# A change to a kernel

A Trainium2 kernel in Tile. Each change is traced through the code before it is run; then its result is given, and at the end why.

## The inputs

From the reference program:

~~~python
D_MODEL = 1024
BATCH = 1
SEQ = 512
DEPTH = 1
DEC_BATCH = 8
DEC_SEQ = 16
PAST_LEN = 128
CHUNK = 64
QBLOCK = 128
ROPE_THETA = 10000.0
LN_EPS = 1e-5
GLA_HEADS = 4
GLA_DK = D_MODEL // 2 // GLA_HEADS
GLA_DV = D_MODEL // GLA_HEADS
GLA_GATE_RANK = 16
GLA_TAU = 16.0
DSA_HEADS = 8
DSA_KV_HEADS = 2
DSA_HEAD_DIM = D_MODEL // DSA_HEADS
IDX_HEADS = 8
IDX_DIM = 64
TOPK_MAX = 256
IDX_W_SCALE = (IDX_HEADS ** -0.5) * (IDX_DIM ** -0.5)
N_GROUPS = 4
EXPERTS_PER_GROUP = 4
N_EXPERTS = N_GROUPS * EXPERTS_PER_GROUP
D_EXPERT = 256
TOP_K_IN_GROUP = 2
ALPHA = (2 * DEPTH) ** 0.25
BETA = (8 * DEPTH) ** -0.25
_SPLIT_SIZES = (GLA_HEADS * GLA_DK, GLA_HEADS * GLA_DK, GLA_HEADS * GLA_DV, GLA_HEADS * GLA_DV, GLA_GATE_RANK,
                DSA_HEADS * DSA_HEAD_DIM, DSA_KV_HEADS * DSA_HEAD_DIM, DSA_KV_HEADS * DSA_HEAD_DIM,
                IDX_HEADS * IDX_DIM, IDX_DIM, IDX_HEADS, D_MODEL, D_MODEL)
D_IN_PROJ = sum(_SPLIT_SIZES)
~~~

The reference program's inputs, by name, type and shape:

~~~text
x_prompt: float32 [1, 512, 1024]
x_sample: float32 [8, 16, 1024]
state_gla: float32 [1, 8, 4, 128, 256]
cache_k: float32 [1, 8, 128, 2, 128]
cache_v: float32 [1, 8, 128, 2, 128]
cache_k_idx: float32 [1, 8, 128, 64]
w_in: float32 [1, 1024, 7256]
w_gla_gate_up: float32 [1, 16, 512]
b_gla_gate: float32 [1, 512]
gla_norm_g: float32 [1, 256]
gla_norm_b: float32 [1, 256]
w_branch_gla: float32 [1, 1024, 1024]
w_branch_dsa: float32 [1, 1024, 1024]
w_out: float32 [1, 1024, 1024]
ln1_g: float32 [1, 1024]
ln1_b: float32 [1, 1024]
w_router_group: float32 [1, 1024, 4]
b_router_group: float32 [1, 4]
w_router_expert: float32 [1, 4, 1024, 4]
b_router_expert: float32 [1, 4, 4]
w_expert_gate: float32 [1, 16, 1024, 256]
w_expert_up: float32 [1, 16, 1024, 256]
w_expert_down: float32 [1, 16, 256, 1024]
ln2_g: float32 [1, 1024]
ln2_b: float32 [1, 1024]
~~~

## The kernel

This version passes the check below. Parts that the changes do not touch are left out, as marked.

~~~python
import math
from contextlib import ExitStack
import numpy as np
import concourse.bass as bass
import concourse.tile as tile
from concourse import mybir
F32 = mybir.dt.float32
F32R = mybir.dt.float32r
I32 = mybir.dt.int32
U32 = mybir.dt.uint32
AF = mybir.ActivationFunctionType
ALU = mybir.AluOpType
AX = mybir.AxisListType
PSUM = bass.MemoryType.PSUM
P = 128
D = 1024
KC = 8
SEQ = 512
NSEQ = 8
TDEC = 16
T = 640
NT = 5
# ... lines 23 to 26 left out
PAST = 128
E = 16
DE = 256
EPS = 1e-5
ALPHA = 2.0 ** 0.25
# ... lines 32 to 36 left out
_UNITS = []
# ... lines 38 to 47 left out
UIDX = {n: i for i, n in enumerate(_UNITS)}
def _rope_tables(dim):
    half = dim // 2
    inv = np.power(np.float32(10000.0), -np.arange(half, dtype=np.float32) / np.float32(half)).astype(np.float32)
    pos = np.concatenate([np.arange(SEQ), np.tile(PAST + np.arange(TDEC), NSEQ)]).astype(np.float32)
    ang = (inv[:, None] * pos[None, :]).astype(np.float32)
    return np.cos(ang).astype(np.float32), np.sin(ang).astype(np.float32)
def _constants():
# ... lines 56 to 72 left out
    c["mask0"] = np.where((j < 64) & (i >= 64), NEG, 0.0)
    c["blk"] = np.where(j // 16 != i // 16, -2e38, 0.0)
    c["dmask"] = (j % 16 == i % 16) * np.float32(IDX_SCALE)
    c["hrep"] = (j == i // 16)
    q = np.arange(4)[None, :, None]
# ... lines 78 to 92 stand in the diff
    w_in = inp["w_in"][0]
    def fm(c):
        return c.reshape(KC, P, P).transpose(1, 0, 2).reshape(P, D)
    def tm(c, half):
        return c[half * 512:(half + 1) * 512].reshape(4, P, 256).transpose(1, 0, 2).reshape(P, D)
# ... lines 98 to 117 left out
    A = {}
# ... lines 119 to 140 left out
        A[g] = np.concatenate([c[n] for n in names], 1)
    return {k: np.ascontiguousarray(v, dtype=np.float32) for k, v in A.items()}
_OUTS = [(T, D), (H, P, DV), (NSEQ, H, P, DV), (P, 2, T), (T, 256), (IDXD, T)]
# ... lines 144 to 151 left out
class Body:
    def __init__(self, tc, A, O, dbg=None, stop=None):
        self.tc, self.nc, self.A, self.O = tc, tc.nc, A, O
        self.dbg = dbg or {}
        self.stop = stop
# ... lines 157 to 162 stand in the diff
        p = self.tc.tile_pool(name=name, bufs=bufs, **kw)
        self.stack.append(p)
        return p.__enter__(), p
    def close(self, p):
        self.stack.remove(p)
        p.__exit__(None, None, None)
    def dump(self, name, ap):
        if name in self.dbg:
            self.nc.sync.dma_start(self.dbg[name], ap)
    def pump(self, n=1):
        for _ in range(n):
# ... lines 174 to 180 left out
        for _ in range(n):
# ... lines 182 to 189 left out
    def consts(self, pool, group):
        names = dict(_CGROUPS)[group]
        c = _constants()
        width = sum(c[n].shape[1] for n in names)
        t = pool.tile([P, width], F32, name=f"c_{group}")
        self.nc.sync.dma_start(t, self.A[group])
        o, r = 0, {}
        for n in names:
            w = c[n].shape[1]
            r[n] = t[:, o:o + w]
            o += w
# ... lines 201 to 221 stand in the diff
        mm = self.nc.tensor.matmul
# ... lines 223 to 225 left out
    def fm(self, name, x, spans):
        hi, lo = self.load_w(name)
        xh, xl = x
        res = []
        for t0, n in spans:
            ps = self.pj.tile([P, 512], F32, tag="pj", name=f"pj_{name}_{t0}")[:, :n]
# ... lines 232 to 236 left out
    def tm(self, name, x):
        w = [self.load_w(name + "a")]
        w.append(self.load_w(name + "b"))
        xh, xl = x
        ps = None
        for t in range(NT):
            if t % 2 == 0:
                ps = self.pj.tile([P, 2, 256], F32, tag="pj", name=f"pj_{name}_{t}")
            o = ps[:, t % 2]
            for k in range(KC):
                hi, lo = w[k // 4]
# ... lines 248 to 253 left out
        self.nc.vector.tensor_tensor(lo, src, hi.bitcast(F32), op=ALU.subtract)
    def rsqrt(self, pool, var, n, tag):
        nc = self.nc
        v = pool.tile([P, n], F32, tag=tag + "v", name=tag + "v")
        y = pool.tile([P, n], F32, tag=tag + "y", name=tag + "y")
        u = pool.tile([P, n], F32, tag=tag + "u", name=tag + "u")
        nc.vector.tensor_scalar(v, var, EPS, None, op0=ALU.add)
        nc.vector.tensor_scalar(y.bitcast(I32), v.bitcast(I32), -0.5, float(0x5F3759DF), op0=ALU.mult, op1=ALU.add)
        for _ in range(3):
            nc.vector.scalar_tensor_tensor(u, y, -0.5, y, op0=ALU.mult, op1=ALU.mult)
            nc.vector.tensor_tensor(u, u, v, op=ALU.mult)
            nc.vector.scalar_tensor_tensor(y, u, 1.5, y, op0=ALU.add, op1=ALU.mult)
        return y
    def run(self):
        self.phases()
        while self.stack:
            self.close(self.stack[-1])
    def phases(self):
# ... lines 272 to 277 stand in the diff
        self.gp0, _gp0 = self.pool("gp0")
# ... lines 279 to 285 stand in the diff
        self.index_proj()
# ... lines 287 to 289 left out
        self.close(_ip)
        self.bg2 = [self.index_select()]
# ... lines 292 to 298 stand in the diff
        self.close(_gp0)
        self.kp, _kp = self.pool("kp", side="left")
# ... lines 301 to 306 left out
        _wp = self.open_w("wp2", "bd7", 2, 2, 1)
        ap, _ap = self.pool("ap")
        while self.bg2:
            self.pump2()
        self.attention(od, ap)
# ... lines 312 to 329 stand in the diff
        self.xh, self.xl = [], []
        for k in range(KC):
            raw = self.ip.tile([P, T], F32, tag="t25", name=f"xr{k}", bufs=9)
            nc.sync.dma_start(raw, self.A["xt"][:, k])
# ... lines 334 to 351 left out
    def small_block(self):
        nc, ip, gp0 = self.nc, self.ip, self.gp0
        self.gr = ip.tile([32, T], F32, name="gr")
# ... lines 355 to 359 left out
        for t0, n, ps in self.fm("small", self.x, [(0, 320), (320, 320)]):
# ... lines 361 to 379 left out
            z = self.at.tile([P, 512], F32, tag="at", name=f"z{t}")
# ... lines 381 to 391 left out
            b = self.at.tile([P, H, P], F32, tag="at", name=f"b{t}")
# ... lines 393 to 399 left out
        C = self.CI
        self.wq = wq = ip.tile([P, 3, IDXH], F32, name="wq")
        wps = self.at.tile([P, 512], F32, tag="at", name="wps")
# ... lines 403 to 408 left out
        wps2 = self.at.tile([P, 512], F32, tag="at", name="wps2")
# ... lines 410 to 422 left out
        self.mask = [self.C["mask0"]] + [self.cp.tile([P, (t + 1) * P], F32, name=f"acc{t}") for t in range(1, 4)]
        self.accs = self.cp.tile([P, 260], F32, name="accs")
    def index_proj(self):
# ... lines 426 to 428 left out
        for u in range(4):
# ... lines 430 to 432 left out
            for i in range(2):
# ... lines 434 to 436 left out
                st = [self.qss[x, :, h * TDEC:(h + 1) * TDEC] for x in (r, o)]
# ... lines 438 to 447 left out
                sc = self.at.tile([P, 512], F32, tag="at", name=f"sc{t}{h}")[:, :n]
# ... lines 449 to 459 left out
        sps = self.at.tile([P, 512], F32, tag="at", name="sps")[:, :256]
        for s in range(NSEQ):
            sc = self.at.tile([P, 512], F32, tag="at", name=f"ss{s}")[:, :256]
# ... lines 463 to 493 left out
    def gla_consts(self):
        nc, gp0 = self.nc, self.gp0
        self.gn = gp0.tile([P, 2, DV], F32, name="gn")
        for i, n in enumerate(("gng", "gnb")):
            a = self.A[n]
            nc.sync.dma_start(self.gn[:, i], bass.AP(tensor=a.tensor, offset=a.offset, ap=[[0, P], [1, DV]]))
        nc.vector.tensor_scalar(self.gn, self.gn, 0.5, None, op0=ALU.mult)
# ... lines 501 to 507 stand in the diff
        self.ogl = [self.op.tile([P, T], F32R, name=f"ogl{i}") for i in range(8)]
# ... lines 509 to 530 left out
        self.m1 = []
# ... lines 532 to 538 left out
        a = gp.tile([P, T], F32, tag="A", name=f"A{h}", bufs=1)
        self.Acur = a
        n8 = T // 8
        d = gp.tile([P, T], F32, tag="E", name=f"d{h}", bufs=2)
# ... lines 543 to 546 left out
        nc.scalar.activation(kk, d, AF.Exp, scale=-1.0)
# ... lines 548 to 552 left out
        pa = self.at.tile([P, 512], F32, tag="at", name=f"pa{h}")
        pb = self.at.tile([P, 512], F32, tag="at", name=f"pb{h}")[:, :P]
# ... lines 555 to 564 left out
            e = gp.tile([P, T], F32, tag="E", name=f"e{h}{s}", bufs=2)[:, :n]
# ... lines 566 to 577 left out
            pa = self.at.tile([P, 512], F32, tag="at", name=f"pa{h}{s}")
# ... lines 579 to 595 left out
                    pb = self.at.tile([P, 512], F32, tag="at", name=f"pb{h}{s}")[:, :P]
# ... lines 597 to 613 left out
        kd = gp.tile([P, T], F32, tag="E", name=f"kd{h}", bufs=2)
# ... lines 615 to 625 left out
        p0 = self.at.tile([P, 512], F32, tag="at", name=f"kp{h}")
        for t in range(4):
            nc.tensor.transpose(p0[:, t * P:(t + 1) * P], kd[:, t * P:(t + 1) * P], self.C["ident"])
        nc.scalar.copy(kt.rearrange("p a b -> p (a b)"), p0)
        p1 = self.at.tile([P, 512], F32, tag="at", name=f"kq{h}")[:, :P]
        nc.tensor.transpose(p1, kd[:, 512:], self.C["ident"])
# ... lines 632 to 635 left out
        mv = gp.tile([P, NT, 2], F32, tag="mv", name=f"mv{h}", bufs=2)
        pos = []
# ... lines 638 to 640 left out
            po = self.at.tile([P, 512], F32, tag="at", name=f"po{h}{t}")[:, :DV]
# ... lines 642 to 646 left out
                    pS = self.at.tile([P, 2, DV], F32, tag="at", name=f"pT{h}{p}")
# ... lines 648 to 663 left out
            st = gp.tile([P, 6], F32, tag="st", name=f"st{h}{t}", bufs=2)
# ... lines 665 to 668 left out
                pS = self.at.tile([P, 512], F32, tag="at", name=f"pS{h}{t}")[:, :DV]
# ... lines 670 to 685 left out
            pt = self.at.tile([P, 2, 2, P], F32, tag="at", name=f"pt{h}{t}")
# ... lines 687 to 692 left out
                    nc.tensor.transpose(pt[:, c, i], o[:, c * P:(c + 1) * P], self.C["ident"])
# ... lines 694 to 705 left out
        for t0, n, ps in self.fm(f"ga{u}", self.x, self.FULL):
# ... lines 707 to 717 left out
        for t0, n, ps in self.fm(f"bg{u}", (self.ogh, self.ogl), self.FULL):
# ... lines 719 to 722 left out
        C = self.C
# ... lines 724 to 735 left out
        for t, ps in self.tm("dv", self.x):
# ... lines 737 to 751 left out
    def attention(self, od, ap):
# ... lines 753 to 755 left out
        rs = ap.tile([P, 512], F32R, name="rs")
# ... lines 757 to 768 left out
    def att_prompt(self, ap, g, t):
# ... lines 770 to 775 left out
        mx = ap.tile([P, 4], F32, tag="mx", name=f"mx{g}{t}", bufs=2)
# ... lines 777 to 779 left out
            ps = self.pj.tile([P, 512], F32, tag="pj", name=f"lg{g}{t}{j}")[:, :n]
# ... lines 781 to 788 left out
        po = self.at.tile([P, 512], F32, tag="at", name=f"pv{g}{t}")
        for kb in range(t + 1):
            pt = self.at.tile([P, 512], F32, tag="at", name=f"ptr{g}{t}{kb}")
            for j in range(4):
                nc.tensor.transpose(pt[:, j * P:(j + 1) * P], pr[j][:, kb * P:(kb + 1) * P], self.C["ident"])
# ... lines 794 to 796 left out
            c = slice(g * P, (g + 1) * P)
            self.mm3(po, self.vdh[:, kb, c], self.vdl[:, kb, c], ph, pl, kb == 0, kb == t)
        pov = po.rearrange("p (j t) -> p j t", j=4)
# ... lines 800 to 807 stand in the diff
        nc.vector.tensor_copy(qs.rearrange("p (s j t) -> p s j t", s=NSEQ, j=4),
                              self.dq[:, 4 * g:4 * g + 4, 512:].rearrange("p j (s t) -> p s j t", t=TDEC))
        mx = ap.tile([P, 4], F32, tag="mx", name=f"mxs{g}", bufs=2)
        sm = ap.tile([P, 4], F32, tag="sm", name=f"sms{g}", bufs=2)
        pr = []
        for b in range(2):
            ps = self.pj.tile([P, 2, 256], F32, tag="pj", name=f"ls{g}{b}")
# ... lines 815 to 826 left out
            for i in range(2):
                p = 2 * b + i
                nc.scalar.activation(q[:, i], ps[:, i], AF.Exp, scale=QK_SCALE, bias=mx[:, p:p + 1],
                                     accum_out=sm[:, p:p + 1])
# ... lines 831 to 834 left out
        po = self.at.tile([P, 512], F32, tag="at", name=f"pvs{g}")
        pn = self.at.tile([P, 512], F32, tag="at", name=f"ptn{g}")
        for p in range(4):
            nc.tensor.transpose(pn[:, p * P:(p + 1) * P], pr[p // 2][:, p % 2, P:], self.C["ident"])
# ... lines 839 to 841 left out
        pp = self.at.tile([P, 512], F32, tag="at", name=f"ptp{g}")
        for p in range(4):
            nc.tensor.transpose(pp[:, p * P:(p + 1) * P], pr[p // 2][:, p % 2, 0:P], self.C["ident"])
# ... lines 845 to 854 left out
    def merge_dsa(self, sp):
# ... lines 856 to 858 left out
        for u in range(8):
            b, m = self.tb[u], self.m1[u]
# ... lines 861 to 866 stand in the diff
                nc.vector.tensor_tensor(m[:, sl], m[:, sl], b[:, sl], op=ALU.add)
# ... lines 868 to 899 stand in the diff
            nc.vector.scalar_tensor_tensor(self.h[t][:, sl], self.h[t][:, sl], ALPHA, ps, op0=ALU.mult, op1=ALU.add)
        for u in range(2):
            for t, ps in self.tm(f"wo{u}", x):
# ... lines 903 to 917 stand in the diff
        self.stack.append(dr)
# ... lines 919 to 941 stand in the diff
        nc.vector.tensor_scalar(self.w4, self.CM["iota"][:, 0:4], -1.0, 4.0, op0=ALU.mult, op1=ALU.add)
# ... lines 943 to 960 stand in the diff
                k = 4 * b + c
                nc.tensor.transpose(pt[:, c], h[:, k * P:(k + 1) * P], self.C["ident"])
            nc.scalar.copy(ht[:, 4 * b:4 * b + 4], pt)
# ... lines 964 to 1014 stand in the diff
        nc.tensor.matmul(pc, self.onesq, self.cum[:, NT], start=True, stop=True)
        w = rp.tile([P, 4, E], F32, name="ovw")
        cnt, nt, base, end = (w[:, i] for i in range(4))
        nc.vector.tensor_copy(cnt, pc)
        nc.vector.tensor_scalar(nt, cnt, 128.5, None, op0=ALU.is_gt)
        for m in range(2, 5):
            nc.vector.scalar_tensor_tensor(nt, cnt, 128.0 * m + 0.5, nt, op0=ALU.is_gt, op1=ALU.add)
        big = rp.tile([P, E, E], F32, name="ovb")
        io = self.CM["iota"]
        nc.vector.tensor_tensor(big, io[:, None, 0:E].to_broadcast([P, E, E]), io[:, 0:E, None].to_broadcast([P, E, E]),
                                op=ALU.is_lt)
        nc.vector.tensor_tensor(big, big, nt[:, None, :].to_broadcast([P, E, E]), op=ALU.mult)
        nc.vector.tensor_reduce(base, big, AX.X, ALU.add)
        nc.vector.tensor_tensor(end, base, nt, op=ALU.add)
        n = NT * 2
        v = rp.tile([P, 3, n], F32, name="ovv")
        pos = self.pos.rearrange("p t i -> p (t i)")
        nc.vector.tensor_tensor(big[:, 0:n], self.oh.rearrange("p t i e -> p (t i) e"),
                                base[:, None, :].to_broadcast([P, n, E]), op=ALU.mult)
        nc.vector.tensor_reduce(v[:, 0], big[:, 0:n], AX.X, ALU.add)
        nc.vector.scalar_tensor_tensor(v[:, 1], v[:, 0], 128.0, pos, op0=ALU.mult, op1=ALU.add)
        nc.vector.tensor_scalar(v[:, 2], pos, 127.5, 1e6, op0=ALU.is_lt, op1=ALU.mult)
        self.ov = rp.tile([P, n], I32, name="ovi")
        nc.vector.scalar_tensor_tensor(self.ov, v[:, 1], -128.0, v[:, 2], op0=ALU.add, op1=ALU.add)
        nc.vector.tensor_tensor(big[:, 0:self.NOV], end[:, None, :].to_broadcast([P, self.NOV, E]),
                                io[:, 0:self.NOV, None].to_broadcast([P, self.NOV, E]), op=ALU.is_le)
        ef = rp.tile([P, self.NOV + 1], F32, name="ef")
        nc.vector.tensor_reduce(ef[:, 0:self.NOV], big[:, 0:self.NOV], AX.X, ALU.add)
        nc.vector.tensor_scalar(ef[:, 0:self.NOV], ef[:, 0:self.NOV], float(E - 1), None, op0=ALU.min)
# ... lines 1044 to 1076 stand in the diff
                k = 4 * b + c
                nc.tensor.transpose(pt[:, c], x[:, k * P:(k + 1) * P], self.C["ident"])
            self.split(xh[:, 4 * b:4 * b + 4], xl[:, 4 * b:4 * b + 4], pt)
        gu = self.pj.tile([P, 512], F32, tag="pj", name="gu")
        for k in range(KC):
# ... lines 1082 to 1095 stand in the diff
            s = slice(n * 512, n * 512 + 512)
# ... lines 1097 to 1103 stand in the diff
            bounds_check=T - 1, oob_is_err=False)
    def scatter(self, y, idx):
        self.nc.gpsimd.indirect_dma_start(
            out=self.yd, out_offset=bass.IndirectOffsetOnAxis(ap=idx, axis=0), in_=y, in_offset=None,
# ... lines 1108 to 1142 stand in the diff
        with tc.If(n > 0):
            nc.sync.dma_start(self.ido.rearrange("(p e) o -> p (e o)", e=self.NOV), self.none[:, 0:self.NOV])
            for c in range(2 * NT):
                nc.gpsimd.indirect_dma_start(
                    out=self.ido, out_offset=bass.IndirectOffsetOnAxis(ap=self.ov[:, c:c + 1], axis=0),
                    in_=self.tok[:, c:c + 1], in_offset=None, bounds_check=self.NOV * P - 1, oob_is_err=False)
            with tc.For_i(0, n, 1) as j:
                e = nc.values_load(self.ei[0:1, bass.ds(j, 1)], engines=[mybir.EngineType.SP], min_val=0, max_val=E - 1)
# ... lines 1151 to 1160 stand in the diff
    from concourse.bass_utils import run_bass_kernel_spmd
    arrays = prep({k: np.asarray(v) for k, v in inputs.items()})
    nc = bacc.Bacc("TRN2", target_bir_lowering=False, num_devices=1)
    A = {n: nc.dram_tensor(f"in_{n}", a.shape, F32, kind="ExternalInput").ap() for n, a in arrays.items()}
    O = [nc.dram_tensor(f"out_{i}", s, F32, kind="ExternalOutput").ap() for i, s in enumerate(_OUTS)]
# ... lines 1166 to 1169 left out
~~~

## The check

Each version is built for the chip and then run in the instruction-level simulator with its race detector on. The run must end, and the outputs must be finite and agree with the reference within bounds. A version can fail by a data race, a semaphore race, a deadlock, NaN or inf, wrong values, a read of memory that it has not written, or a refusal by the build. The simulator fills memory that was never written with NaN and refuses most reads of bytes that still belong to an earlier tile. Tile gives a tile its slot at its first write; tiles of one tag take their slots in the order in which the code first writes them, while other ready work may be reordered; a deadlock over slots is found when the kernel is built.

## Change 1, to the kernel above

~~~diff
--- before.py
+++ after.py
@@ -78,15 +78,17 @@
     r = np.arange(P)[None, None, :]
     c["rsel"] = (np.arange(P)[:, None, None] == (2 * q + r // 64) * 16 + r % 16).reshape(P, 512)
     c["sut"] = (j < i)
-    c["iota"] = np.broadcast_to(np.arange(32)[None, :], (P, 32))
+    c["iota"] = np.broadcast_to(np.arange(P)[None, :], (P, P))
     c["tokv"] = 256 * (np.arange(10)[None, :] // 2) + np.arange(10)[None, :] % 2 + 2 * j
+    c["tile0"] = np.broadcast_to(P * np.arange(NT)[None, :], (P, NT))
     return {k: np.ascontiguousarray(v, dtype=np.float32) for k, v in c.items()}
 _CGROUPS = [
-    ("ca", ["ident", "cosd", "sind", "mask0", "even", "odd"]),
+    ("c0", ["ident"]),
+    ("ca", ["cosd", "sind", "mask0", "even", "odd"]),
     ("ci", ["cosi", "sini", "blk", "dmask", "hrep"]),
     ("cg", ["up", "us", "m8", "l8", "l16"]),
     ("cr", ["rsel"]),
-    ("cm", ["sut", "iota", "tokv"]),
+    ("cm", ["sut", "iota", "tokv", "tile0"]),
 ]
 def prep(inp):
     x = np.concatenate([inp["x_prompt"].reshape(SEQ, D), inp["x_sample"].reshape(P, D)])
@@ -157,6 +159,7 @@
         self.bg = []
         self.stack = []
         self.wtiles = {}
+        self.wsets = []
         self.wnext = 0
     def pool(self, name, side="right", bufs=1, space=None):
         kw = dict(space=space) if space else dict(side=side, reuse_waits="tile")
@@ -201,21 +204,26 @@
         return r
     def load_w(self, name):
         n = UIDX[name]
-        while self.wnext <= min(n + self.ahead, self.wend):
+        end = next(s[0] for s in self.wsets if n <= s[0])
+        self.ahead_w(min(n + self.ahead, end))
+        return self.wtiles.pop(n)
+    def open_w(self, pool, last, raw, bufs, ahead, side="right"):
+        p, h = self.pool(pool, side)
+        self.ahead = ahead
+        self.wsets.append((UIDX[last], p, raw, bufs))
+        return h
+    def ahead_w(self, n):
+        while self.wnext <= min(n, self.wsets[-1][0]):
             self.wtiles[self.wnext] = self._load_w(self.wnext)
             self.wnext += 1
-        return self.wtiles.pop(n)
-    def open_w(self, pool, last, raw, bufs, ahead):
-        self.wp, h = self.pool(pool)
-        self.wraw, self.wb, self.ahead, self.wend = raw, bufs, ahead, UIDX[last]
-        return h
     def _load_w(self, n):
         nc = self.nc
         name = _UNITS[n]
-        raw = self.wp.tile([P, D], F32, tag="wraw", name=f"wr_{name}", bufs=self.wraw)
+        _, wp, nraw, nw = next(s for s in self.wsets if n <= s[0])
+        raw = wp.tile([P, D], F32, tag="wraw", name=f"wr_{name}", bufs=nraw)
         nc.sync.dma_start(raw, self.A["w"][n])
-        hi = self.wp.tile([P, D], F32R, tag="whi", name=f"wh_{name}", bufs=self.wb)
-        lo = self.wp.tile([P, D], F32R, tag="wlo", name=f"wl_{name}", bufs=self.wb)
+        hi = wp.tile([P, D], F32R, tag="whi", name=f"wh_{name}", bufs=nw)
+        lo = wp.tile([P, D], F32R, tag="wlo", name=f"wl_{name}", bufs=nw)
         self.split(hi, lo, raw)
         return hi, lo
     def mm3(self, out, ah, al, bh, bl, start, stop):
@@ -272,6 +280,7 @@
         tc, nc, A = self.tc, self.nc, self.A
         self.pj, _pj = self.pool("pj", bufs=4, space=PSUM)
         self.at, _at = self.pool("at", bufs=4, space=PSUM)
+        self.c0, _c0 = self.pool("c0", side="left")
         self.cp, _cp = self.pool("cp", side="left")
         _wp = self.open_w("wp", "gb7", 2, 3, 2)
         self.xp, _xp = self.pool("xp")
@@ -279,7 +288,7 @@
         self.ip, _ip = self.pool("ip")
         self.load_x()
         self.CI = self.consts(self.ip, "ci")
-        self.C = self.consts(self.cp, "ca")
+        self.C = {**self.consts(self.c0, "c0"), **self.consts(self.cp, "ca")}
         self.CG = self.consts(self.gp0, "cg")
         self.small_block()
         self.index_init()
@@ -292,7 +301,6 @@
         self.gla()
         self.drain()
         self.close(self._gp)
-        self.hp, _hp = self.pool("hp", side="left")
         self.mp, _mp = self.pool("mp", side="left")
         self.merge_gla()
         self.close(self._op)
@@ -312,18 +320,17 @@
         self.close(_ap)
         self.close(_kp)
         sp, _sp = self.pool("sp", side="left")
+        _wl = self.open_w("wl", "wo3b", 2, 6, 1, side="left")
         self.merge_dsa(sp)
         self.close(_wp)
         self.close(_od)
         self.er, _er = self.pool("er")
         self.rp, _rp = self.pool("rp")
-        _wp = self.open_w("wp3", "wo3b", 2, 6, 4)
         lp, _lp = self.pool("lp")
         self.out_proj(lp)
         self.close(_lp)
-        self.close(_wp)
-        self.close(_sp)
-        self.close(_mp)
+        for p in (_wl, _sp, _mp, self._ma, _cp):
+            self.close(p)
         self.moe()
     def load_x(self):
         nc = self.nc
@@ -501,7 +508,7 @@
         self.qeo = gp0.tile([P, 2, P], F32, name="qeo")
         nc.gpsimd.memset(self.qeo, 0.0)
     def gla(self):
-        self.ma, _ma = self.pool("ma", side="left")
+        self.ma, self._ma = self.pool("ma", side="left")
         self.op, self._op = self.pool("op")
         self.gp, self._gp = self.pool("gp")
         self.ogh = [self.op.tile([P, T], F32R, name=f"ogh{i}") for i in range(8)]
@@ -800,8 +807,8 @@
         self.split(self.odh[:, 4 * g:4 * g + 4, sl], self.odl[:, 4 * g:4 * g + 4, sl], pov)
     def att_sample(self, ap, g, rs):
         nc = self.nc
-        pk = self.hp.tile([P, NSEQ, P], F32, tag="hx", name=f"pk{g}", bufs=NT)
-        pv = self.hp.tile([P, NSEQ, P], F32, tag="hx", name=f"pv{g}", bufs=NT)
+        pk = ap.tile([P, NSEQ, P], F32, tag="pk", name=f"pk{g}", bufs=2)
+        pv = ap.tile([P, NSEQ, P], F32, tag="pk", name=f"pv{g}", bufs=2)
         nc.sync.dma_start(pk, self.A["pk"][g])
         nc.sync.dma_start(pv, self.A["pv"][g])
         qs = ap.tile([P, 512], F32, tag="qh", name=f"qs{g}", bufs=1)
@@ -861,6 +868,8 @@
             pools = ((sp, 2), (sp, 2)) if u == 0 else ((self.mp, 12), (self.ma, 4) if u < 5 else (self.mp, 12))
             self.mh.append(pools[0][0].tile([P, T], F32R, tag="mm", name=f"mh{u}", bufs=pools[0][1]))
             self.ml.append(pools[1][0].tile([P, T], F32R, tag="mm", name=f"ml{u}", bufs=pools[1][1]))
+            if u == 7:
+                self.ahead = 4
             for t0, n, ps in self.fm(f"bd{u}", x, self.FULL):
                 sl = slice(t0, t0 + n)
                 nc.vector.scalar_tensor_tensor(b[:, sl], b[:, sl], 1.0, ps, op0=ALU.add, op1=ALU.mult)
@@ -868,32 +877,35 @@
                 nc.scalar.activation(self.mh[u][:, sl], m[:, sl], AF.Copy, scale=0.5)
                 nc.vector.scalar_tensor_tensor(self.ml[u][:, sl], m[:, sl], 0.5, self.mh[u][:, sl].bitcast(F32),
                                                op0=ALU.mult, op1=ALU.subtract)
+            if u >= 2:
+                self.ahead_w(UIDX["bd7"] + (u - 1))
     def bcast(self, tile_, src, n):
         self.nc.sync.dma_start(tile_, bass.AP(tensor=src.tensor, offset=src.offset, ap=[[0, P], [1, n]]))
-    def layer_norm(self, pool, r, g, b, tag):
-        nc = self.nc
-        st = pool.tile([P, 2, 6], F32, tag=tag + "st", name=tag + "st", bufs=2)
-        mv = pool.tile([P, 3], F32, tag=tag + "mv", name=tag + "mv", bufs=2)
-        for i in range(2):
-            nc.vector.bn_stats(st[:, i], r[:, i * 512:(i + 1) * 512])
-        nc.vector.bn_aggr(mv[:, 0:2], st)
-        rs = self.rsqrt(pool, mv[:, 1:2], 1, tag)
-        nc.vector.scalar_tensor_tensor(mv[:, 2:3], mv[:, 0:1], -1.0, rs, op0=ALU.mult, op1=ALU.mult)
-        nc.scalar.activation(r, r, AF.Identity, scale=rs, bias=mv[:, 2:3])
-        nc.vector.tensor_tensor(r, r, g, op=ALU.mult)
-        nc.vector.tensor_tensor(r, r, b, op=ALU.add)
+    def norm_stats(self, pool, r, tag, n=1):
+        nc = self.nc
+        st = pool.tile([P, n, 2, 6], F32, tag=tag + "st", name=tag + "st", bufs=2)
+        mv = pool.tile([P, n, 2], F32, tag=tag + "mv", name=tag + "mv", bufs=2)
+        for j in range(n):
+            for i in range(2):
+                nc.vector.bn_stats(st[:, j, i], r[j][:, i * 512:(i + 1) * 512])
+            nc.vector.bn_aggr(mv[:, j], st[:, j])
+        rs = self.rsqrt(pool, mv[:, :, 1], n, tag)
+        mr = pool.tile([P, n], F32, tag=tag + "mr", name=tag + "mr", bufs=2)
+        nc.vector.scalar_tensor_tensor(mr, mv[:, :, 0], -1.0, rs, op0=ALU.mult, op1=ALU.mult)
+        return rs, mr
     def out_proj(self, lp):
         nc = self.nc
-        self.CM = self.consts(self.hp, "cm")
+        self.CM = self.consts(self.rp, "cm")
+        self.h = []
+        for t in range(NT):
+            x = self.er.tile([P, D], F32, name=f"h{t}")
+            nc.sync.dma_start(x, self.A["x"][t * P:(t + 1) * P])
+            self.h.append(x)
         ln1 = lp.tile([P, 2, D], F32, name="ln1")
         self.bcast(ln1[:, 0], self.A["ln1g"], D)
         self.bcast(ln1[:, 1], self.A["ln1b"], D)
-        self.h = []
-        for t in range(NT):
-            x = self.hp.tile([P, D], F32, tag="hx", name=f"h{t}", bufs=NT)
-            nc.sync.dma_start(x, self.A["x"][t * P:(t + 1) * P])
-            self.h.append(x)
         self.moe_init()
+        self.prefetch(self.NR1)
         x = (self.mh, self.ml)
         def res(t, u, ps):
             sl = slice(u * 256, (u + 1) * 256)
@@ -903,15 +915,25 @@
                 res(t, u, ps)
         last = [self.tm("wo2", x), self.tm("wo3", x)]
         for t in range(NT):
+            h = self.h[t]
             for u in range(2):
                 _, ps = next(last[u])
                 res(t, 2 + u, ps)
-            self.layer_norm(self.rp, self.h[t], ln1[:, 0], ln1[:, 1], "l1")
-            self.dump(f"h{t}", self.h[t])
-            self.route(t)
+            rs, mr = self.norm_stats(self.rp, [h], "l1")
+            nc.scalar.activation(h, h, AF.Identity, scale=rs, bias=mr)
+            nc.vector.tensor_tensor(h, h, ln1[:, 0], op=ALU.mult)
+            nc.vector.tensor_tensor(h, h, ln1[:, 1], op=ALU.add)
+            self.dump(f"h{t}", h)
+            self.logits(lp, t)
+            if t == 2:
+                self.route(0, 3)
+        self.route(3, 2)
     NOV = 9
     NONE = 4096
-    NRAW = 8
+    NR1 = 8
+    NR2 = 7
+    NLAST = 2
+    NEW = 8
     def moe_init(self):
         nc, tc, rp = self.nc, self.tc, self.rp
         dr = tc.tile_pool(name="dr", bufs=1, space=bass.MemoryType.DRAM)
@@ -919,23 +941,25 @@
         dr = dr.__enter__()
         self.hd = dr.tile([T, D], F32, name="hd")
         self.yd = dr.tile([2 * T, D], F32, name="yd")
-        self.ids = dr.tile([E * P, 1], I32, name="ids")
         self.ido = dr.tile([self.NOV * P, 1], I32, name="ido")
         none = rp.tile([P, E], I32, name="none")
         nc.vector.memset(none, self.NONE)
         self.none = none
-        nc.sync.dma_start(self.ids.rearrange("(p e) o -> p (e o)", e=E), none)
         self.wr = rp.tile([P, KC, 20], F32, name="wr")
         nc.sync.dma_start(self.wr, self.A["wr"])
         self.br = rp.tile([P, 20], F32, name="br")
         self.bcast(self.br, self.A["br"], 20)
+        self.lg = rp.tile([P, NT, 20], F32, name="lg")
         self.oh = rp.tile([P, NT, 2, E], F32, name="oh")
         self.cum = rp.tile([P, NT + 1, E], F32, name="cum")
         nc.vector.memset(self.cum[:, 0], 0.0)
         self.gate = rp.tile([P, NT, 2], F32, name="gate")
         self.pos = rp.tile([P, NT, 2], F32, name="pos")
+        self.place = rp.tile([P, NT * 2, P], F32, name="place")
         self.tok = rp.tile([P, NT * 2], I32, name="tok")
         nc.vector.tensor_copy(self.tok, self.CM["tokv"])
+        self.idn = rp.tile([P, NT * 2], F32, name="idn")
+        nc.vector.tensor_scalar(self.idn, self.CM["tokv"], float(self.NONE), None, op0=ALU.subtract)
         self.onesq = rp.tile([P, P], F32, name="onesq")
         nc.vector.memset(self.onesq, 1.0)
         self.w4 = rp.tile([P, 4], F32, name="w4")
@@ -943,18 +967,14 @@
         self.xb = [self.er.tile([P, D], F32, name=f"xb{i}") for i in range(2)]
         for x in self.xb:
             nc.gpsimd.memset(x, 0.0)
-        self.eraw, self.enext = {}, 0
-    def first_max(self, v, mx, oh, tmp):
-        nc = self.nc
-        nc.vector.tensor_reduce(mx, v, AX.X, ALU.max)
-        nc.vector.scalar_tensor_tensor(tmp[:, 0:4], v, mx, self.w4, op0=ALU.is_equal, op1=ALU.mult)
-        nc.vector.tensor_reduce(tmp[:, 4:5], tmp[:, 0:4], AX.X, ALU.max)
-        nc.vector.tensor_scalar(oh, self.w4, tmp[:, 4:5], None, op0=ALU.is_equal)
-    def route(self, t):
-        nc, rp = self.nc, self.rp
+        for i in range(2 * NT):
+            nc.sync.dma_start(self.yd[i * P:(i + 1) * P], self.xb[i % 2])
+        self.eraw, self.enext, self.nraw = {}, 0, 0
+    def logits(self, lp, t):
+        nc = self.nc
         h = self.h[t]
         nc.sync.dma_start(self.hd[t * P:(t + 1) * P], h)
-        ht = rp.tile([P, KC, P], F32, tag="ht", name=f"ht{t}", bufs=1)
+        ht = lp.tile([P, KC, P], F32, tag="ht", name=f"ht{t}", bufs=2)
         for b in range(2):
             pt = self.at.tile([P, 4, P], F32, tag="at", name=f"hp{t}{b}")
             for c in range(4):
@@ -964,51 +984,92 @@
         ps = self.at.tile([P, 512], F32, tag="at", name=f"lr{t}")[:, :20]
         for k in range(KC):
             nc.tensor.matmul(ps, ht[:, k], self.wr[:, k], start=k == 0, stop=k == KC - 1)
-        lg = rp.tile([P, 20], F32, tag="lg", name=f"lg{t}", bufs=2)
-        nc.vector.tensor_tensor(lg, ps, self.br, op=ALU.add)
-        w = rp.tile([P, 48], F32, tag="rw", name=f"rw{t}", bufs=2)
-        og, o1, o2, el, ex = w[:, 0:4], w[:, 4:8], w[:, 8:12], w[:, 12:16], w[:, 16:20]
-        gmx, m1, m2, se = w[:, 20:21], w[:, 21:22], w[:, 22:23], w[:, 23:24]
-        tmp, tm16 = w[:, 24:29], w[:, 32:48]
-        g = lg[:, 0:4]
-        self.first_max(g, gmx, og, tmp)
-        t16 = tm16.rearrange("p (g e) -> p g e", e=4)
-        nc.vector.tensor_tensor(t16, lg[:, 4:20].rearrange("p (g e) -> p g e", e=4),
-                                og[:, :, None].to_broadcast([P, 4, 4]), op=ALU.mult)
-        nc.vector.tensor_reduce(el, t16.rearrange("p g e -> p e g"), AX.X, ALU.add)
-        self.first_max(el, m1, o1, tmp)
+        nc.vector.tensor_tensor(self.lg[:, t], ps, self.br, op=ALU.add)
+    def first_max(self, v, mx, oh, tmp, n):
+        nc = self.nc
+        w4 = self.w4[:, None, :].to_broadcast([P, n, 4])
+        nc.vector.tensor_reduce(mx, v, AX.X, ALU.max)
+        nc.vector.tensor_tensor(tmp, v, mx[:, :, None].to_broadcast([P, n, 4]), op=ALU.is_equal)
+        nc.vector.tensor_tensor(tmp, tmp, w4, op=ALU.mult)
+        m = self.rp.tile([P, n], F32, tag="fm", name="fm", bufs=2)
+        nc.vector.tensor_reduce(m, tmp, AX.X, ALU.max)
+        nc.vector.tensor_tensor(oh, w4, m[:, :, None].to_broadcast([P, n, 4]), op=ALU.is_equal)
+    def route(self, t0, n):
+        nc, rp = self.nc, self.rp
+        ts = slice(t0, t0 + n)
+        lg = self.lg[:, ts]
+        w4 = rp.tile([P, 6, n, 4], F32, name=f"rw{t0}")
+        og, o1, o2, el, tmp, ex = (w4[:, i] for i in range(6))
+        w1 = rp.tile([P, 4, n], F32, name=f"rs{t0}")
+        gmx, m1, m2, se = (w1[:, i] for i in range(4))
+        w16 = rp.tile([P, n, 4, 4], F32, name=f"rx{t0}")
+        g = lg[:, :, 0:4]
+        self.first_max(g, gmx, og, tmp, n)
+        nc.vector.tensor_tensor(w16, lg[:, :, 4:20].rearrange("p n (g e) -> p n g e", e=4),
+                                og[:, :, :, None].to_broadcast([P, n, 4, 4]), op=ALU.mult)
+        nc.vector.tensor_reduce(el, w16.rearrange("p n g e -> p n e g"), AX.X, ALU.add)
+        self.first_max(el, m1, o1, tmp, n)
         nc.vector.scalar_tensor_tensor(el, o1, -3e38, el, op0=ALU.mult, op1=ALU.add)
-        self.first_max(el, m2, o2, tmp)
-        oh = self.oh[:, t]
+        self.first_max(el, m2, o2, tmp, n)
+        oh = self.oh[:, ts]
         for i, o in enumerate((o1, o2)):
-            nc.vector.tensor_tensor(oh[:, i].rearrange("p (g e) -> p g e", e=4), og[:, :, None].to_broadcast([P, 4, 4]),
-                                    o[:, None, :].to_broadcast([P, 4, 4]), op=ALU.mult)
-        both = rp.tile([P, E], F32, tag="both", name=f"both{t}", bufs=2)
-        nc.vector.tensor_tensor(both, oh[:, 0], oh[:, 1], op=ALU.add)
-        nc.vector.tensor_tensor(self.cum[:, t + 1], self.cum[:, t], both, op=ALU.add)
-        pp = self.at.tile([P, 512], F32, tag="at", name=f"pp{t}")[:, :E]
-        nc.tensor.matmul(pp, self.CM["sut"], both, start=True, stop=t == 0)
-        if t:
-            nc.tensor.matmul(pp, self.onesq, self.cum[:, t], start=False, stop=True)
-        pv = rp.tile([P, 2, E], F32, tag="pv", name=f"pv{t}", bufs=2)
-        ei = rp.tile([P, 2], F32, tag="ei", name=f"ei{t}", bufs=2)
-        nc.vector.tensor_tensor(pv, oh, self.CM["iota"][:, None, 0:E].to_broadcast([P, 2, E]), op=ALU.mult)
-        nc.vector.tensor_reduce(ei, pv, AX.X, ALU.add)
-        nc.vector.tensor_tensor(pv, oh, pp[:, None, :].to_broadcast([P, 2, E]), op=ALU.mult)
-        nc.vector.tensor_reduce(self.pos[:, t], pv, AX.X, ALU.add)
-        slot = rp.tile([P, 2], I32, tag="slot", name=f"slot{t}", bufs=2)
-        nc.vector.scalar_tensor_tensor(slot, self.pos[:, t], float(E), ei, op0=ALU.mult, op1=ALU.add)
+            nc.vector.tensor_tensor(oh[:, :, i].rearrange("p n (g e) -> p n g e", e=4),
+                                    og[:, :, :, None].to_broadcast([P, n, 4, 4]),
+                                    o[:, :, None, :].to_broadcast([P, n, 4, 4]), op=ALU.mult)
+        both = rp.tile([P, n, E], F32, name=f"both{t0}")
+        nc.vector.tensor_tensor(both, oh[:, :, 0], oh[:, :, 1], op=ALU.add)
+        for i in range(n):
+            nc.vector.tensor_tensor(self.cum[:, t0 + i + 1], self.cum[:, t0 + i], both[:, i], op=ALU.add)
+        pp = self.at.tile([P, 512], F32, tag="at", name=f"pp{t0}")[:, :n * E]
+        nc.tensor.matmul(pp, self.CM["sut"], both.rearrange("p n e -> p (n e)"), start=True, stop=False)
+        nc.tensor.matmul(pp, self.onesq, self.cum[:, ts].rearrange("p n e -> p (n e)"), start=False, stop=True)
+        ids = rp.tile([P, n, 2, E], F32, name=f"ids{t0}")
+        nc.vector.tensor_tensor(ids, oh, self.idn[:, 2 * t0:2 * (t0 + n)].rearrange("p (n i) -> p n i", i=2)[
+            :, :, :, None].to_broadcast([P, n, 2, E]), op=ALU.mult)
+        pv = rp.tile([P, n, 2, E], F32, name=f"pv{t0}")
+        ppv = pp.rearrange("p (n e) -> p n e", e=E)
         for i in range(2):
-            nc.gpsimd.indirect_dma_start(
-                out=self.ids, out_offset=bass.IndirectOffsetOnAxis(ap=slot[:, i:i + 1], axis=0),
-                in_=self.tok[:, 2 * t + i:2 * t + i + 1], in_offset=None, bounds_check=E * P - 1, oob_is_err=False)
-        nc.vector.tensor_scalar(ex, g, gmx, None, op0=ALU.subtract)
-        nc.scalar.activation(ex, ex, AF.Exp, accum_out=se)
+            nc.vector.tensor_tensor(pv[:, :, i], oh[:, :, i], ppv, op=ALU.mult)
+        nc.vector.tensor_reduce(self.pos[:, ts], pv, AX.X, ALU.add)
+        j0, m = 2 * t0, 2 * n
+        nc.vector.tensor_tensor(self.place[:, j0:j0 + m], self.CM["iota"][:, None, :].to_broadcast([P, m, P]),
+                                self.pos[:, ts].rearrange("p t i -> p (t i)")[:, :, None].to_broadcast([P, m, P]),
+                                op=ALU.is_equal)
+        if t0 == 0:
+            self.lps = self.pj.tile([P, 512], F32, tag="pj", name="lps")[:, 0:E]
+        for j in range(m):
+            nc.tensor.matmul(self.lps, self.place[:, j0 + j], ids.rearrange("p t i e -> p (t i) e")[:, j],
+                             start=j0 + j == 0, stop=j0 + j == 2 * NT - 1)
+        nc.vector.tensor_tensor(ex, g, gmx[:, :, None].to_broadcast([P, n, 4]), op=ALU.subtract)
+        nc.scalar.activation(ex, ex, AF.Exp)
+        nc.vector.tensor_reduce(se, ex, AX.X, ALU.add)
         nc.vector.tensor_tensor(m2, m2, m1, op=ALU.subtract)
         nc.scalar.activation(m2, m2, AF.Exp)
-        nc.vector.tensor_scalar(m1, m2, 1.0, se, op0=ALU.add, op1=ALU.mult)
-        nc.vector.reciprocal(self.gate[:, t, 0:1], m1)
-        nc.vector.tensor_tensor(self.gate[:, t, 1:2], self.gate[:, t, 0:1], m2, op=ALU.mult)
+        nc.vector.scalar_tensor_tensor(m1, m2, 1.0, se, op0=ALU.add, op1=ALU.mult)
+        gt = self.gate[:, ts]
+        nc.vector.reciprocal(gt[:, :, 0], m1)
+        nc.vector.tensor_tensor(gt[:, :, 1], gt[:, :, 0], m2, op=ALU.mult)
+    def last_experts(self):
+        nc, rp = self.nc, self.rp
+        k = self.NLAST
+        n = 2 * NT
+        gr = rp.tile([P, n, k], F32, name="lgr")
+        nc.vector.tensor_tensor(gr, self.oh.rearrange("p t i e -> p (t i) e")[:, :, E - k:],
+                                self.gate.rearrange("p t i -> p (t i)")[:, :, None].to_broadcast([P, n, k]), op=ALU.mult)
+        ps = self.at.tile([P, 512], F32, tag="at", name="lgs")[:, 0:k]
+        for j in range(n):
+            nc.tensor.matmul(ps, self.place[:, j], gr[:, j], start=j == 0, stop=j == n - 1)
+        self.gs = rp.tile([P, k], F32, name="gs")
+        nc.vector.tensor_copy(self.gs, ps)
+        tk = rp.tile([P, k], F32, name="tk")
+        nc.vector.tensor_copy(tk, self.lst[:, 1, E - k:])
+        tr = rp.tile([P, k, NT], F32, name="tr")
+        nc.vector.tensor_tensor(tr, tk[:, :, None].to_broadcast([P, k, NT]),
+                                self.CM["tile0"][:, None, :].to_broadcast([P, k, NT]), op=ALU.subtract)
+        self.rows = self.ep.tile([P, k, NT, P], F32R, name="rows")
+        for i in range(k):
+            nc.vector.tensor_tensor(self.rows[:, i], self.CM["iota"][:, None, :].to_broadcast([P, NT, P]),
+                                    tr[:, i, :, None].to_broadcast([P, NT, P]), op=ALU.is_equal)
     def overflow_rows(self):
         nc, rp = self.nc, self.rp
         pc = self.at.tile([P, 512], F32, tag="at", name="pcnt")[:, :E]
@@ -1044,33 +1105,35 @@
         nc.vector.tensor_copy(ef[:, self.NOV:], end[:, E - 1:E])
         self.ei = rp.tile([P, self.NOV + 1], I32, name="eix")
         nc.vector.tensor_copy(self.ei, ef)
-    def fetch_expert(self, e, i):
+    def fetch_expert(self, e, i, raw):
         src = self.A["wgu"] if i < 4 else self.A["wdn"]
         s = src[e] if isinstance(e, int) else src[bass.ds(e, 1)].rearrange("o p k c -> (o p) k c")
-        raw = self.er.tile([P, D], F32, tag="eraw", name=f"er{i}", bufs=self.NRAW)
         if i < 4:
             self.nc.sync.dma_start(raw.rearrange("p (k c) -> p k c", k=2), s[:, 2 * i:2 * i + 2])
         else:
             self.nc.sync.dma_start(raw, s[:, i - 4])
         return raw
+    def raw_tile(self, name):
+        n = self.nraw % (self.NR1 + self.NR2)
+        self.nraw += 1
+        if n < self.NR1:
+            return self.er.tile([P, D], F32, tag="eraw", name=name, bufs=self.NR1)
+        return self.ep.tile([P, D], F32, tag="eraw2", name=name, bufs=self.NR2)
     def prefetch(self, n):
         while self.enext < min(n, 6 * E):
-            self.eraw[self.enext] = self.fetch_expert(self.enext // 6, self.enext % 6)
+            self.eraw[self.enext] = self.fetch_expert(self.enext // 6, self.enext % 6, self.raw_tile("er"))
             self.enext += 1
-    def split_expert(self, raws):
-        w = []
-        for i, raw in enumerate(raws):
-            hi = self.ep.tile([P, D], F32R, tag="ehi", name=f"eh{i}", bufs=9)
-            lo = self.ep.tile([P, D], F32R, tag="elo", name=f"el{i}", bufs=9)
-            self.nc.scalar.copy(hi, raw)
-            eng = self.nc.gpsimd if i in (2, 5) else self.nc.vector
-            eng.tensor_tensor(lo, raw, hi.bitcast(F32), op=ALU.subtract)
-            w.append((hi, lo))
-        return w
-    def expert(self, x, w, y):
+    def split_part(self, raw, i):
+        hi = self.ep.tile([P, D], F32R, tag="ehi", name=f"eh{i}", bufs=self.NEW)
+        lo = self.ep.tile([P, D], F32R, tag="elo", name=f"el{i}", bufs=self.NEW)
+        self.nc.scalar.copy(hi, raw)
+        eng = self.nc.gpsimd if i in (2, 5) else self.nc.vector
+        eng.tensor_tensor(lo, raw, hi.bitcast(F32), op=ALU.subtract)
+        return hi, lo
+    def expert(self, x, w, put):
         nc, wp = self.nc, self.ep
-        xh = wp.tile([P, KC, P], F32R, tag="xh", name="exh", bufs=2)
-        xl = wp.tile([P, KC, P], F32R, tag="xl", name="exl", bufs=2)
+        xh = wp.tile([P, KC, P], F32R, tag="xh", name="exh", bufs=1)
+        xl = wp.tile([P, KC, P], F32R, tag="xl", name="exl", bufs=1)
         for b in range(2):
             pt = self.at.tile([P, 4, P], F32, tag="at", name=f"xt{b}")
             for c in range(4):
@@ -1082,14 +1145,14 @@
             hi, lo = w[k // 2]
             c = slice(k % 2 * 512, k % 2 * 512 + 512)
             self.mm3(gu, xh[:, k], xl[:, k], hi[:, c], lo[:, c], k == 0, k == KC - 1)
-        hd = wp.tile([P, DE], F32, tag="hd", name="hd", bufs=2)
+        hd = wp.tile([P, DE], F32, tag="hd", name="hd", bufs=1)
         nc.scalar.activation(hd, gu[:, 0:DE], AF.Silu)
         nc.vector.tensor_tensor(hd, hd, gu[:, DE:], op=ALU.mult)
         pt = self.at.tile([P, 4, P], F32, tag="at", name="hdt")[:, 0:2]
         for c in range(2):
             nc.tensor.transpose(pt[:, c], hd[:, c * P:(c + 1) * P], self.C["ident"])
-        hh = wp.tile([P, 2, P], F32R, tag="hh", name="hh", bufs=2)
-        hl = wp.tile([P, 2, P], F32R, tag="hl", name="hl", bufs=2)
+        hh = wp.tile([P, 2, P], F32R, tag="hh", name="hh", bufs=1)
+        hl = wp.tile([P, 2, P], F32R, tag="hl", name="hl", bufs=1)
         self.split(hh, hl, pt)
         for n in range(2):
             ps = self.pj.tile([P, 512], F32, tag="pj", name=f"y{n}")
@@ -1097,7 +1160,7 @@
             for c in range(2):
                 hi, lo = w[4 + c]
                 self.mm3(ps, hh[:, c], hl[:, c], hi[:, s], lo[:, s], c == 0, c == 1)
-            nc.scalar.copy(y[:, s], ps)
+            put(s, ps)
     def gather(self, x, idx):
         self.nc.gpsimd.indirect_dma_start(
             out=x, out_offset=None, in_=self.hd, in_offset=bass.IndirectOffsetOnAxis(ap=idx, axis=0),
@@ -1108,35 +1171,71 @@
             bounds_check=2 * T - 1, oob_is_err=False)
     def moe(self):
         nc, rp = self.nc, self.rp
-        self.ep, _ep = self.pool("ep")
-        lst = rp.tile([P, 2, E], I32, name="lst")
-        nc.sync.dma_start(lst[:, 0], self.ids.rearrange("(p e) o -> p (e o)", e=E))
+        self.ep, _ep = self.pool("ep", side="left")
+        self.prefetch(self.NR1 + self.NR2)
+        self.lst = lst = rp.tile([P, 2, E], I32, name="lst")
+        nc.vector.tensor_scalar(lst[:, 0], self.lps, float(self.NONE), None, op0=ALU.add)
         nc.vector.tensor_scalar(lst[:, 1], lst[:, 0], 1, None, op0=ALU.logical_shift_right)
-        self.overflow_rows()
-        ln2 = rp.tile([P, 2, D], F32, name="ln2")
-        self.bcast(ln2[:, 0], self.A["ln2g"], D)
-        self.bcast(ln2[:, 1], self.A["ln2b"], D)
         self.gather(self.xb[0], lst[:, 1, 0:1])
+        self.ln2 = self.ep.tile([P, 2, D], F32, name="ln2")
+        self.bcast(self.ln2[:, 0], self.A["ln2g"], D)
+        self.bcast(self.ln2[:, 1], self.A["ln2b"], D)
+        last = []
         for e in range(E):
             if e + 1 < E:
                 self.gather(self.xb[(e + 1) % 2], lst[:, 1, e + 1:e + 2])
-            self.prefetch(6 * e + 6 + self.NRAW)
-            w = self.split_expert([self.eraw.pop(6 * e + i) for i in range(6)])
-            y = self.ep.tile([P, D], F32, tag="ey", name=f"ey{e}", bufs=2)
-            self.expert(self.xb[e % 2], w, y)
-            self.scatter(y, lst[:, 0, e:e + 1])
+            w = [self.split_part(self.eraw.pop(6 * e + i), i) for i in range(6)]
+            self.prefetch(6 * e + 6 + self.NR1 + self.NR2)
+            if e < E - self.NLAST:
+                y = self.ep.tile([P, D], F32, tag="ey", name=f"ey{e}", bufs=2)
+                self.expert(self.xb[e % 2], w, lambda s, ps: nc.scalar.copy(y[:, s], ps))
+                self.scatter(y, lst[:, 0, e:e + 1])
+            else:
+                i = e - (E - self.NLAST)
+                yh = self.ep.tile([P, D], F32R, tag="ey", name=f"eyh{e}", bufs=2)
+                yl = self.ep.tile([P, D], F32R, tag="eyl", name=f"eyl{e}", bufs=self.NLAST)
+                g = self.gs[:, i:i + 1]
+                def put(s, ps):
+                    nc.scalar.activation(yh[:, s], ps, AF.Copy, scale=g)
+                    nc.vector.scalar_tensor_tensor(yl[:, s], ps, g, yh[:, s].bitcast(F32), op0=ALU.mult,
+                                                   op1=ALU.subtract)
+                self.expert(self.xb[e % 2], w, put)
+                last.append((yh, yl))
+            if e == 0:
+                self.last_experts()
+                self.overflow_rows()
+                for t in range(NT):
+                    nc.gpsimd.tensor_scalar(self.h[t], self.h[t], ALPHA, None, op0=ALU.mult)
+            if e == E - self.NLAST - 1:
+                self.overflow()
+                self.combine()
         for t in range(NT):
-            nc.vector.tensor_scalar(self.h[t], self.h[t], ALPHA, None, op0=ALU.mult)
-        self.overflow()
+            self.finish(t, last)
+    def combine(self):
+        nc = self.nc
         for t in range(NT):
             h = self.h[t]
             src = self.yd[2 * t * P:2 * (t + 1) * P].rearrange("(p i) c -> p i c", i=2)
             for i in range(2):
-                y = self.er.tile([P, D], F32, tag="eraw", name=f"yf{t}{i}", bufs=self.NRAW)
+                y = self.raw_tile(f"yf{t}{i}")
                 nc.sync.dma_start(y, src[:, i])
                 nc.vector.scalar_tensor_tensor(h, y, self.gate[:, t, i:i + 1], h, op0=ALU.mult, op1=ALU.add)
-            self.layer_norm(rp, h, ln2[:, 0], ln2[:, 1], "l2")
-            nc.sync.dma_start(self.O[0][t * P:(t + 1) * P], h)
+    def finish(self, t, last):
+        nc, h = self.nc, self.h[t]
+        n = 2 * len(last)
+        for c in range(2):
+            s = slice(c * 512, c * 512 + 512)
+            ps = self.pj.tile([P, 512], F32, tag="pj", name=f"yt{t}{c}")
+            for i, y in enumerate(last):
+                for j in range(2):
+                    nc.tensor.matmul(ps, self.rows[:, i, t], y[j][:, s], start=i + j == 0, stop=2 * i + j == n - 1)
+            nc.vector.tensor_tensor(h[:, s], h[:, s], ps, op=ALU.add)
+        rs, mr = self.norm_stats(self.rp, [h], "l2")
+        nc.scalar.activation(h, h, AF.Identity, scale=rs, bias=mr)
+        for c, eng in ((slice(0, 640), nc.vector), (slice(640, D), nc.gpsimd)):
+            eng.tensor_tensor(h[:, c], h[:, c], self.ln2[:, 0, c], op=ALU.mult)
+            eng.tensor_tensor(h[:, c], h[:, c], self.ln2[:, 1, c], op=ALU.add)
+        nc.sync.dma_start(self.O[0][t * P:(t + 1) * P], h)
     def overflow(self):
         nc, tc = self.nc, self.tc
         n = nc.values_load(self.ei[0:1, self.NOV:self.NOV + 1], min_val=0, max_val=self.NOV)
@@ -1151,10 +1250,13 @@
                 idx = self.rp.tile([P, 2], I32, name="oidx")
                 nc.sync.dma_start(idx[:, 0:1], self.ido[bass.ds(j * P, P)])
                 nc.vector.tensor_scalar(idx[:, 1:2], idx[:, 0:1], 1, None, op0=ALU.logical_shift_right)
-                self.gather(self.xb[0], idx[:, 1:2])
-                w = self.split_expert([self.fetch_expert(e, i) for i in range(6)])
+                x = self.ep.tile([P, D], F32, tag="ey", name="exo", bufs=2)
+                nc.vector.memset(x, 0.0)
+                self.gather(x, idx[:, 1:2])
+                raw = self.place.rearrange("p j c -> p (j c)")[:, 0:D]
+                w = [self.split_part(self.fetch_expert(e, i, raw), i) for i in range(6)]
                 y = self.ep.tile([P, D], F32, tag="ey", name="eyo", bufs=2)
-                self.expert(self.xb[0], w, y)
+                self.expert(x, w, lambda s, ps: nc.scalar.copy(y[:, s], ps))
                 self.scatter(y, idx[:, 0:1])
 def kernel(**inputs):
     import concourse.bacc as bacc
~~~

### Trace

1. Hunks in order.
- Constants: `iota` widens to 128 columns, `tile0` is new, `ident` moves to group `c0`.
- `load_w`/`open_w`/`ahead_w`: weight sets are kept in `wsets`.
- `phases`: pool `hp` is removed; `wl` (left, raw 2, hi/lo 6) opens before `merge_dsa`; `_wl, _sp, _mp, _ma, _cp` close before `moe`.
- `att_sample`: `pk`, `pv` move to `ap`, tag `pk`, bufs 2.
- `merge_dsa`: `ahead_w` preloads `wo` units.
- `norm_stats` replaces `layer_norm`; `h` moves to `er`; `prefetch(8)` comes early.
- `moe_init`: `ids` is removed, `yd` is zero-filled, `place`, `idn`, `lg` are new.
- `route` is batched; `lps` is a `pj` PSUM tile.
- `last_experts`, `raw_tile` (`eraw` 8, `eraw2` 7), `split_part` (bufs 8), single-buffered expert tiles.
- `moe`, `combine`, `finish`; `overflow` moves to e = 13 and reuses `place` as raw.

2. Does the `wl` preload exceed six slots? At u = 2..7 `ahead_w(bd7 + u - 1)` runs to bd7+1..bd7+6. `bd7+1` upward are taken as the eight `wo` units, since `wl` ends at `wo3b`; `_UNITS` is left out. At u = 2 the call also loads bd4..bd7 into `wp2` (bufs 2): the split of bd5 waits for bd3's matmuls, which are written later but depend only on bd3's split and free `pj` slots. Tile gives slots at first write and reorders other ready work, so this drains. Six `wo` units fill six slots. With `ahead` = 4, `load_w("wo0a")` asks for index 4 and loads nothing; `wo1a` loads index 6 after `wo0`'s matmuls, `wo1b` index 7, which needs `wo0b` released, also done. `wo2a..wo3b` are four live units, within six.

3. Is `lps` safe in `pj` (bufs 4)? It is first written in `route(0, 3)` at t = 2 and read in `moe`. The two `tm` generators each hold one tile per pair of t, so `lps` plus two is three slots of four; at t = 4 the new tiles take freed slots. The group runs j = 0..5 then 6..9, with `start` at 0 and `stop` at 9. The Trainium skill, PSUM — Partial Sum Buffer, states that a starting matmul clears the bits of its own bank only; live tiles have separate banks, so the intervening `wo` matmuls leave the group intact.

4. Values of the list. `ids = oh * (tokv - 4096)`, `place[p, j, :]` is one-hot at `pos` when `pos` < 128, else zero. The sum at (slot, e) is `tokv - 4096` or 0; adding 4096 yields `tokv` or `NONE`. These integers are below 2^13 and exact in fp32. `pp` for t0 = 0 adds `onesq @ cum[:, 0:3]`, with `cum[:, 0]` memset to zero and 1, 2 written just above. `w16.rearrange` and `oh[:, :, i]` views have three free dims after the partition; `ids` is [P, n, 2, E], three as well.

5. Does `combine` read unwritten or late `yd` rows? `yd` has 1280 rows; the fill covers i = 0..9, 10 × 128 = 1280, from `xb` tiles memset to 0. Experts 14 and 15 never scatter their main rows, so those stay 0 and are added in `finish` through `rows`, where `tk - tile0` equals `iota` only for the token's tile; `NONE >> 1` = 2048 matches nothing, and `gs` is 0 there. Stale `xb` rows are finite. Overflow rows of every expert are scattered before `combine`. `h` is scaled by ALPHA once at e = 0, after `hd` was stored in `logits`; Tile orders the write after that DMA's read.

6. Raw slots by hand. Allocation n uses `eraw` when n mod 15 < 8, else `eraw2`. Before the loop n = 0..14 are loaded. At expert e, splits free 6e..6e+5, then the prefetch goes to min(6e+21, 96). At e = 0 that is 15..20, six `eraw` slots freed by 0..5. At e = 13 parts 78..83 are split and 84..95 are outstanding for experts 14 and 15. Mod 15: 84..89 give 9..14, six `eraw2` tiles; 90..95 give 0..5, six `eraw` tiles. `combine` then allocates n = 96..105: 96, 97 are `eraw` (two free slots), 98..104 are `eraw2` (one free slot, from part 83), 105 is `eraw`. Tile's slots come from a free pool, so 98..104 can cycle through the single free slot, each released after its `scalar_tensor_tensor`; otherwise they wait for expert 14's splits, which need `ehi` slots freed by expert 13 and do not depend on `combine`. No cycle arises either way.

7. Does the `If` block need slots held across it? Inside, `x` and `y` take tag `ey` (bufs 2); `x` is read only by transposes. Expert 13's `ey13` is released after its scatter, before the block. Six `ehi`/`elo` of eight are needed and expert 13's are released. `raw` is a view of `place` (1280 columns, first 1024 used); `last_experts` read `place` at e = 0, and the six DMA-then-split rounds on one tile are ordered by read-before-overwrite dependencies. `x` is memset before the gather. After the block `yh14`, `yh15` hold both `ey` slots until `finish`, and nothing else asks for that tag.

8. Is `ehi` at 8 enough? Expert e+1 splits two parts early; parts 2.. wait for expert e's gate matmuls to release, which come earlier in the code. `xh` at bufs 1 only serialises.

9. Space in the MoE phase, KiB per partition. `er`: h 20, xb 8, eraw 32 = 60. `ep`: eraw2 28, ehi/elo 64, xh/xl 8, hd 1, hh/hl 2, ey 8, eyl 8, ln2 8, rows 5 = 132. `rp`: place 5, CM 271 floats about 1.1, ovb 1, the rest about 7.1, near 14.2. `c0` 0.5. The named pools sum to about 207 against the roughly 208 usable given by the Trainium skill, SBUF — State Buffer. In bytes: 61440 + 135168 + 512 = 197120, leaving about 15,700 of about 212,800 for `rp`, which needs about 14,500. It fits if `xp` and the first `wp` are closed in the lines left out. The `merge_dsa` and `out_proj` totals cannot be formed.

10. Operand legality. `rows` is written as F32R by VectorE, `yh` by ScalarE and `yl` by VectorE, so both matmul operands in `finish` are F32R. GpSimd touches only SBUF `h` and `ln2`. Each VectorE op has at most one PSUM input (`ppv`, `lps`, `ps`). All SBUF inputs start at partition 0. `ey` mixes F32 and F32R at equal size. `mask` and `C` in `cp` are last used in attention; `ident` survives in `c0`. `pk` and `pv` fill both slots per g; their readers are left out, and g = 1 waits on g = 0 only.

11. Weighing. No certain fault appears in the printed lines. The possible ones, in order of being met, are SBUF space with `wl` (56 KiB) open beside `wp2`, then the slot wait of `combine` on `eraw2` around the `If`. The riskiest new access is `combine`'s read of `yd` rows for experts 14 and 15, closed by `nc.sync.dma_start(self.yd[i * P:(i + 1) * P], self.xb[i % 2])`. The forecast is a pass, with a build refusal as the main alternative.

Verdict before the run: it passes the check (chance of passing: 57 in 100).

### Result

The version passed the check.

## Why change 1 passed

A near version deadlocked:

~~~text
DeadlockException: Deadlock detected!
Tile er2_9904 (needed by I-9840, BassTileConditionalBlock from kernel.py::1246) is waiting for a slot of tag 'eraw2' of pool 'ep' (bufs=7); only 6 of that tag's slots are held (by er0_9535, er1_9537, er2_9539, er3_9639, er4_9641, er5_9643), but this control-flow block can't start until as many are free as its body uses.
If the tiles on a line above must be live at the same time, raise bufs= for their tag or give some of them another tag.
  line 1269, in kernel: with tile.TileContext(nc) as tc:
~~~

From that version to this one (the hunks that bear on the fault; 2 others are left out):

~~~diff
--- before.py
+++ after.py
@@ -1106,8 +1106,7 @@
         self.ei = rp.tile([P, self.NOV + 1], I32, name="eix")
         nc.vector.tensor_copy(self.ei, ef)
-    def fetch_expert(self, e, i):
+    def fetch_expert(self, e, i, raw):
         src = self.A["wgu"] if i < 4 else self.A["wdn"]
         s = src[e] if isinstance(e, int) else src[bass.ds(e, 1)].rearrange("o p k c -> (o p) k c")
-        raw = self.raw_tile(f"er{i}")
         if i < 4:
             self.nc.sync.dma_start(raw.rearrange("p (k c) -> p k c", k=2), s[:, 2 * i:2 * i + 2])
@@ -1255,8 +1251,11 @@
                 nc.sync.dma_start(idx[:, 0:1], self.ido[bass.ds(j * P, P)])
                 nc.vector.tensor_scalar(idx[:, 1:2], idx[:, 0:1], 1, None, op0=ALU.logical_shift_right)
-                self.gather(self.xb[0], idx[:, 1:2])
-                w = self.split_expert([self.fetch_expert(e, i) for i in range(6)])
+                x = self.ep.tile([P, D], F32, tag="ey", name="exo", bufs=2)
+                nc.vector.memset(x, 0.0)
+                self.gather(x, idx[:, 1:2])
+                raw = self.place.rearrange("p j c -> p (j c)")[:, 0:D]
+                w = [self.split_part(self.fetch_expert(e, i, raw), i) for i in range(6)]
                 y = self.ep.tile([P, D], F32, tag="ey", name="eyo", bufs=2)
-                self.expert(self.xb[0], w, lambda s, ps: nc.scalar.copy(y[:, s], ps))
+                self.expert(x, w, lambda s, ps: nc.scalar.copy(y[:, s], ps))
                 self.scatter(y, idx[:, 0:1])
 def kernel(**inputs):
~~~

The most fragile place is `self.overflow()`, called at `e == E - self.NLAST - 1` (e = 13), while the prefetched raw parts 84..95 of experts 14 and 15 are live. The deciding rule comes from the message: a control-flow block cannot start until as many slots of a tag are free as its body uses, apart from those that the body's own tiles already hold.

In the near version `fetch_expert` called `raw = self.raw_tile(f"er{i}")` inside the block. With `nraw` at 96, the six fetches are 96..101, which are 6..11 mod 15: two `eraw` tiles, then four `eraw2` tiles, the first named `er2`, matching `er2_9904`. Parts 84..89 (9..14 mod 15) hold six of the seven `eraw2` slots, matching `er0_9535` to `er5_9643`. Their readers are expert 14's splits, which first write their `ehi`/`elo` tiles after the block's own and so come after the block: one slot is free and stays the only one. The build found this deadlock, so no program existed.

The line that keeps this version right is `raw = self.place.rearrange("p j c -> p (j c)")[:, 0:D]`: the body stages through a tile that is already allocated and last read in `last_experts`, and asks for no `eraw2` slot. Its two `ey` and six `ehi`/`elo` tiles find their tags free.

Gathering into `exo` also spares `self.xb[0]`, which already holds expert 14's rows; that overwrite is not run. The simulator pass settles nothing about the chip.

The trace in hindsight. Step 7 decided it: it asked which slots the `If` block needs and found `raw` to be a view of `place`. Step 6's count of six held `eraw2` tiles matches the message, but step 7 did not apply it to the block, and step 11 named the `yd` read as riskiest.

Step 10 is false in "GpSimd touches only SBUF `h` and `ln2`": it also runs `split_part`'s subtract for i in (2, 5) on `raw`, `hi`, `lo`, and memsets `xb`; all are SBUF.

Steps 2, 9 and 10 rested on left-out lines (`_UNITS`, pool closes, `pk`/`pv` readers); step 9's `rp` size was an estimate. The pass settles the space doubt and `combine`'s slot wait.

To carry over. When a Tile `If` or `For_i` block is moved to a point where prefetched tiles are still live, list every tag its body shares with those tiles, and compare the number of that tag's tiles the body uses with the tag's `bufs` minus the live tiles that the body does not use and whose last readers come after the block and cannot be reordered ahead of it.
